# A change to a kernel

A Trainium2 kernel in Tile. Each change is traced through the code before it is run; then its result is given, and at the end why.

## The inputs

From the reference program:

~~~python
D_MODEL = 2048
BATCH = 1
SEQ = 256
DEPTH = 2
GRID_W = 64
CTX_LEN = 256
N_MIXERS = 3
EXPAND = 2
D_BRANCH = EXPAND * D_MODEL
FNET_GROUPS = 16
FNET_GROUP_DIM = D_BRANCH // FNET_GROUPS
ATTN_HEAD_DIM = 64
ATTN_Q_HEADS = D_BRANCH // ATTN_HEAD_DIM
ATTN_KV_HEADS = 8
ATTN_GROUP = ATTN_Q_HEADS // ATTN_KV_HEADS
WINDOW = 128
ATTN_BLOCK = 128
ROPE_BASE = 10000.0
GMLP_CHUNK = 128
GMLP_GROUPS = 16
GMLP_GROUP_DIM = D_BRANCH // GMLP_GROUPS
EPS = 1e-6
NEG_INF = -1e30
kernel_name = 'hybrid_fnet_swa_gmlp_prefix_dit'
_drawn_inputs = setup_inputs
def setup_inputs(seed: int = 0) -> dict:
    key = jax.random.key(seed)
    ks = jax.random.split(key, 18)
    n_of = [len(range(m, DEPTH, N_MIXERS)) for m in range(N_MIXERS)]
    kvw2 = 2 * ATTN_KV_HEADS * ATTN_HEAD_DIM
    def nrm(k, shape, s):
        return jax.random.normal(k, shape, jnp.float32) * s
    return {
        'x': nrm(ks[0], (BATCH, SEQ, D_MODEL), 1.0),
        'c': nrm(ks[1], (BATCH, D_MODEL), 1.0),
        'ctx': nrm(ks[2], (BATCH, CTX_LEN, D_MODEL), 1.0),
        'c_ctx': nrm(ks[3], (D_MODEL,), 1.0),
        'norm_g': 1.0 + nrm(ks[4], (DEPTH, D_MODEL), 0.02),
        'ada_w': nrm(ks[5], (DEPTH, D_MODEL, 3 * D_MODEL), 0.5 * D_MODEL ** -0.5),
        'ada_b': nrm(ks[6], (DEPTH, 3 * D_MODEL), 0.02),
        'w_out': nrm(ks[7], (DEPTH, D_BRANCH, D_MODEL), D_BRANCH ** -0.5),
        'fnet_w_in': nrm(ks[8], (n_of[0], D_MODEL, 2 * D_BRANCH), D_MODEL ** -0.5),
        'fnet_w_mix': nrm(ks[9], (n_of[0], FNET_GROUPS, FNET_GROUP_DIM, FNET_GROUP_DIM), FNET_GROUP_DIM ** -0.5),
        'attn_w_in': nrm(ks[10], (n_of[1], D_MODEL, 2 * D_BRANCH + kvw2), D_MODEL ** -0.5),
        'attn_sink': nrm(ks[11], (n_of[1], ATTN_Q_HEADS), 0.5),
        'gmlp_w_in': nrm(ks[12], (n_of[2], D_MODEL, 3 * D_BRANCH), D_MODEL ** -0.5),
        'gmlp_w_s': nrm(ks[13], (n_of[2], GMLP_GROUPS, GMLP_CHUNK, GMLP_CHUNK), GMLP_CHUNK ** -0.5),
        'gmlp_b_s': 1.0 + nrm(ks[14], (n_of[2], GMLP_GROUPS, GMLP_CHUNK), 0.02),
        'gmlp_ln_g': 1.0 + nrm(ks[15], (n_of[2], D_BRANCH), 0.02),
        'gmlp_ln_b': nrm(ks[16], (n_of[2], D_BRANCH), 0.02),
        'final_g': 1.0 + nrm(ks[17], (D_MODEL,), 0.02),
    }
def setup_inputs(seed=0):
    import zlib
    import numpy as np
    out = dict(_drawn_inputs(seed))
    spreads = {}
    factors = {'ctx': 4.084, 'norm_g': 8.0, 'ada_b': 4.499, 'attn_sink': 8.0, 'final_g': 2.823}
    for name, (base, spread) in spreads.items():
        noise = np.random.default_rng([zlib.crc32(name.encode()), seed]).standard_normal(out[name].shape)
        drawn = base * np.exp(spread * noise) if base else spread * noise
        out[name] = __import__('jax').numpy.asarray(drawn.astype(out[name].dtype))
    for name, factor in factors.items():
        out[name] = (out[name] * factor).astype(out[name].dtype)
    return out
~~~

## The kernel

This version passes the check below. Parts that the changes do not touch are left out, as marked.

~~~python
from contextlib import ExitStack, contextmanager, nullcontext
import numpy as np
import concourse.bass as bass
import concourse.tile as tile
from concourse import mybir
from concourse._compat import with_exitstack
from concourse.masks import make_identity
F32 = mybir.dt.float32
F32R = mybir.dt.float32r
F16 = mybir.dt.float16
AF = mybir.ActivationFunctionType
ALU = mybir.AluOpType
AX = mybir.AxisListType
P = 128
D = 2048
KT = D // P
DB = 4096
NB = DB // P
# ... lines 19 to 26 left out
def tile_dit(ctx: ExitStack, tc: tile.TileContext, a: dict, out: bass.AP):
# ... lines 28 to 30 left out
    rawp = ctx.enter_context(tc.tile_pool(name="raw", bufs=3))
    wsp = ctx.enter_context(tc.tile_pool(name="ws", bufs=6))
# ... lines 33 to 38 left out
    def raw(src, q=None):
        t = rawp.tile([P, D], F32, tag="raw", name="raw")
# ... lines 41 to 44 left out
    def act(dt=F32):
        return actp.tile([P, 512], dt, tag="act", name="act")
# ... lines 47 to 55 left out
        h = wsp.tile([P, 1024], F32R, tag="ws", name="wh")
        l = wsp.tile([P, 1024], F32R, tag="ws", name="wl")
# ... lines 58 to 76 left out
    def bits(dst, src, *ops):
        ops = [(c, op) for op, c in ops] + [(None, None)]
        kw = dict(op0=ops[0][1])
        if ops[1][1] is not None:
# ... lines 81 to 108 left out
    def split16(t, i, up):
        w = wsp.tile([P, 2, 1024], F16, tag="ws", name="wf")
# ... lines 111 to 120 left out
    def rsqrt(pool, src, w, tag, ahead=None, high=None):
# ... lines 122 to 124 left out
        if ahead is None:
# ... lines 126 to 132 left out
        if high is not None:
# ... lines 134 to 161 left out
        m = wsp.tile([P, 8, 127], F32, tag="ws", name="wm")
        fold_end[0] = V.tensor_tensor(m, v[:, :, 0, :], v[:, :, 1, :], op=ALU.subtract).ins
        if g < 2:
            t = wsp.tile([P, 8, 127], F32, tag="ws", name="wp")
# ... lines 166 to 194 left out
    with tc.tile_pool(name="st", reuse_waits="tile", bufs=1, side="right") as st:
# ... lines 196 to 214 left out
        ring = [["raw", -1] for _ in range(3)] + [["raw2", -1], ["raw2", 0]] + [["raw3", -1] for _ in range(2)]
        def raw_st(src, until, slots=7, kind=None):
            slot = min([r for r in ring[:slots] if kind in (None, r[0])], key=lambda r: r[1])
# ... lines 218 to 268 left out
                hl = [wsp.tile([P, 1024], F32R, tag="ws", name=n_) for n_ in ("xh", "xl")]
# ... lines 270 to 334 left out
        def fill_pe(n):
            for _ in range(n):
# ... lines 337 to 343 left out
        def opening_step(p):
# ... lines 345 to 351 left out
            us_ = units.get(p, ())
            fl = fills.get(p, (4, 4))
# ... lines 354 to 358 left out
            elif us_:
                for k in us_:
                    dft_unit(k, (0,))
            elif fl[0]:
# ... lines 363 to 380 left out
            elif p > 6 and fl[1]:
# ... lines 382 to 409 left out
            mt = wsp.tile([P, 2, GD], F32, tag="ws", name="mt")
# ... lines 411 to 436 left out
        wsr = wsp.tile([P, 512], F32, tag="ws", name="wsr")
# ... lines 438 to 450 left out
        spw = wsp.tile([P, 1024], F32R, tag="ws", name="spw")
# ... lines 452 to 485 left out
            l = wsp.tile([P, 8, 127], F32R, tag="ws", name=f"w{nm}l")
            h = wsp.tile([P, 8, 127], F32R, tag="ws", name=f"w{nm}h")
# ... lines 488 to 494 left out
            m = wsp.tile([P, 8, 127], F32, tag="ws", name="wm")
# ... lines 496 to 538 left out
    fd = [dram.tile([P, 512], F32, name=f"fd{b}") for b in range(NB)]
# ... lines 540 to 560 left out
    for g in range(G):
        for j in {13: (8, 9), 14: (10, 11)}.get(g, (g - 5,) if 5 <= g < 13 else ()):
# ... lines 563 to 583 left out
        elif g == 4:
# ... lines 585 to 591 left out
        elif g > 4:
# ... lines 593 to 608 left out
        elif g > 2:
# ... lines 610 to 631 left out
        elif 2 < g < G - 1:
            part(parts[:1])
        elif g == G - 1:
# ... lines 635 to 683 left out
    def ada_jobs():
# ... lines 685 to 703 left out
                                wf = wsp.tile([P, 1024], F32, tag="ws", name="wa")
# ... lines 705 to 710 left out
        while True:
# ... lines 712 to 726 left out
    def scan_loads1(n):
        for j in [next(scans1) for _ in range(n)]:
# ... lines 729 to 735 left out
    def scan_sums():
        while pend:
            t, c = pend.pop(0)
            S.activation(t, t, AF.Square, accum_out=c)
    def scan_loads(n):
        for j in [next(scans) for _ in range(n)]:
# ... lines 742 to 763 left out
    with tc.tile_pool(name="yp", reuse_waits="tile", bufs=32) as ypool:
        ys = []
        for b in range(NB):
            y = ypool.tile([P, 512], F32, tag="y", name="y")
            ys.append(y)
        hs = []
        hs_end = [None] * 3
        def make_hs(k):
            xt = act()
            hs_end[2] = nc.gpsimd.dma_start(xt, a["xT"][:, k, :]).ins
            hl = actp.tile([P, 1024], F16, tag="act", name="act")
# ... lines 775 to 784 left out
        def y_split0(i):
            for j in range(2):
                k = i % 16 * 2 + j
                if k < 28:
                    if i < 16:
                        t = (ypool if k > 1 else actp).tile([P, 1024], F16, tag="y" if k > 1 else "act", name="y")
# ... lines 791 to 796 left out
                last_cast[0] = S.activation(h, ys[k], AF.Copy, scale=up).ins
                last_sub[0] = V.scalar_tensor_tensor(l, ys[k], up, h if k < 28 else h.bitcast(F32), op0=ALU.mult, op1=ALU.subtract).ins
                yy[i, j] = (h, l)
        if True:
            def z_out(b, o, dn):
                y = ys[b]
# ... lines 803 to 807 left out
                if b >= 4:
                    with tc.issue_after(hs_end[0]) if b < 8 else nullcontext():
                        for _ in range(0 if b in (12, 20) else 1):
                            next(ada)
            zt, sc, sb = {}, {}, {4 + i: as_b(nrm[:, 38 + 2 * i : 40 + 2 * i]) for i in range(2)}
            def z_load(b):
                if b < NB:
# ... lines 815 to 817 left out
            o4 = [psum() for _ in range(4)]
# ... lines 819 to 835 left out
            for b in range(4):
                with tc.issue_after(last_dma[0]):
                    nc.sync.dma_start(ys[b], fd[b])
# ... lines 839 to 841 left out
            for b in range(4, NB):
                t, (up_, dn_) = zt.pop(b), sc.pop(b)
                w = [split16(t, i, up_) for i in range(2)]
                with tc.issue_after(last_cast[0]):
                    for i in [i for i in ysq if i < b - 1]:
                        S.activation(ysq.pop(i), ys[i], AF.Square, accum_out=scn[:, 80 + i : 81 + i])
                    scan_sums()
                z_load(b + 2)
                with tc.issue_after(last_dma[0]):
                    nc.sync.dma_start(ys[b], fd[b])
                o = psum()
                for k in range(KT):
                    if k == 1 and b + 1 < NB:
# ... lines 855 to 921 left out
        for i in range(32):
            sw, kg = i // 16, i % 16
            if kg == 0:
                o = [psum() for _ in range(8)]
# ... lines 926 to 929 left out
            if i < 14:
                scan_loads({6: 1, 7: 1, 8: 1, 9: 1}.get(i, 2))
            scan_loads1(w_rate.get(i, 0))
# ... lines 933 to 940 left out
            elif i == 31:
# ... lines 942 to 953 left out
            with tc.issue_after(last_sub[0]):
                for _ in range(ada_rate.get(i, 1)):
                    next(ada)
            edge = kg in (0, 15)
            for j, b in [(j, b) for b in range(8) for j in range(2)] if edge else [(j, b) for j in range(2) for b in range(8)]:
# ... lines 959 to 965 left out
                with tc.issue_after(st_end[0]) if last else nullcontext():
                    e = mm3(o[b], w[j][0][:, q], w[j][1][:, q], *yy[i, j], kg + j == 0, kg * 2 + j == NB - 1)
# ... lines 968 to 1001 left out
    r_ps = [psum()[:, 0:N] for _ in range(2)]
# ... lines 1003 to 1025 left out
    with tc.tile_pool(name="h1", reuse_waits="tile", bufs=12) as h1p:
        hz, zx = [], []
        v01, vs = [], []
        dsc = h1p.tile([P, 8], F32, name="dsc", bufs=1)
        ksc = h1p.tile([P, 7], F32, name="ksc", bufs=1)
        kx, ku, hdn = (ksc[:, c : c + 1] for c in (4, 5, 6))
        sqs1 = h1p.tile([P, 8, 2], F32, name="sqs1", bufs=1)
        ident16 = h1p.tile([P, P], F16, name="ident16", bufs=1)
        S.copy(ident16, ident)
        kT = []
        with tc.tile_pool(name="kvp", reuse_waits="tile", bufs=2) as kvp:
# ... lines 1037 to 1039 left out
            for k in range(KT):
                if k % 2 == 0:
                    zx.append(h1p.tile([P, 1024], F16, tag="h1", name="hzx"))
                z2 = zx[k // 2][:, k % 2 * 512 : k % 2 * 512 + 512], kvp.tile([P, 512], F16, tag="hz", name="hz", bufs=16)
# ... lines 1044 to 1069 left out
            def loads2(n):
                for j in [next(scans1) for _ in range(n)]:
# ... lines 1072 to 1074 left out
            o = [[psum() for _ in range(2)] for _ in range(4)]
# ... lines 1076 to 1131 left out
            dn = [actp.tile([P, 4, 2, 64], F32, tag="act", name="dn") for _ in range(2)]
            for i in range(2):
                V.tensor_scalar(dn[i].bitcast(I32), ex[:, i * N : (i + 1) * N].rearrange("p (h d) -> p h d", d=64).unsqueeze(2).broadcast_to([P, 4, 2, 64]), 23, None, op0=ALU.logical_shift_left)
            for tb in range(4):
                t = vs[tb][0]
                va = actp.tile([P, 8, P], F16, tag="act", name="v")
# ... lines 1138 to 1142 left out
        def layer1_f32(sl):
            xt = [sl.tile([P, D], F32, name=f"xt{tb}") for tb in range(2)]
            hT = sl.tile([P, KT, N], F32, name="hT")
            yT = sl.tile([P, NB, N], F32, name="yT")
# ... lines 1147 to 1156 left out
                n = rawp.tile([P, D], F32, tag="raw", name="raw")
# ... lines 1158 to 1164 left out
                pT = wsp.tile([P, 4, N], F32, tag="ws", name="pT")
# ... lines 1166 to 1171 left out
                    S.activation(p, o, AF.Exp, bias=m[:, 0:1], scale=-1.0, accum_out=m[:, 1:2])
                    S.activation(m[:, 2:3], m[:, 0:1], AF.Exp, bias=sink[:, h : h + 1])
                    V.scalar_tensor_tensor(m[:, 1:2], m[:, 1:2], 1.0 / PS, m[:, 2:3], op0=ALU.mult, op1=ALU.add)
                    V.reciprocal(m[:, 1:2], m[:, 1:2])
                    V.tensor_scalar(p, p, m[:, 1:2], 1.0 / PS, op0=ALU.mult, op1=ALU.mult)
                    o = psum()
                    for kb in range(4):
                        PE.transpose(o[:, kb * P : (kb + 1) * P], p[:, kb * P : (kb + 1) * P], ident)
                    S.copy(pT[:, :, tb * P : (tb + 1) * P], o.rearrange("p (k c) -> p k c", k=4))
                for kb in range(4):
                    PE.matmul(oo, v[:, kb], pT[:, kb], start=kb == 0, stop=kb == 3)
            for hk in range(8):
                oq = [psum() for _ in range(2)]
                for kg in range(4):
                    w = raw(a["wq"][hk, kg])
                    for k in range(kg * 4, kg * 4 + 4):
                        for tb in range(2):
                            PE.matmul(oq[tb], hT[:, k, tb * P : (tb + 1) * P], w[:, k % 4 * 512 : k % 4 * 512 + 512], start=k == 0, stop=k == KT - 1)
                qT = wsp.tile([P, 4, N], F32, tag="ws", name="qT")
                for tb in range(2):
                    qr = act()
                    roped(qr, oq[tb], tb, actp, "act", tab=tab)
                    o = psum()
                    for j in range(4):
                        PE.transpose(o[:, j * P : (j + 1) * P], qr[:, j * P : (j + 1) * P], ident)
                    S.copy(qT[:, :, tb * P : (tb + 1) * P], o.rearrange("p (j c) -> p j c", j=4))
                two = actp.tile([P, 4, 2, 64], F32, tag="act", name="two")
                for i in range(2):
                    V.tensor_copy(two[:, :, i], kv[0][:, :, hk * 64 : hk * 64 + 64])
                o = psum()
                for t in range(4):
                    PE.transpose(o[:, t * P : (t + 1) * P], two[:, t].rearrange("p i c -> p (i c)"), ident)
                kT = act()
                S.copy(kT, o)
                for j in range(4):
                    b = hk * 4 + j
                    oo, oz = psum()[:, 0:N], psum()[:, 0:N]
                    for hh in range(2):
                        r = slice(hh * 64, hh * 64 + 64)
                        head(2 * b + hh, r, qT[:, j], kT, kv[1][:, :, hk * 64 : hk * 64 + 64], oo[r])
                    w = raw(a["wz1"][b])
                    for k in range(KT):
                        PE.matmul(oz, w[:, k * P : (k + 1) * P], hT[:, k], start=k == 0, stop=k == KT - 1)
                    t = act()[:, 0:N]
                    S.activation(t, oz, AF.Tanh, scale=0.5)
                    V.scalar_tensor_tensor(t, t, 1.0, oz, op0=ALU.add, op1=ALU.mult)
                    V.scalar_tensor_tensor(yT[:, b], oo, 0.5, t, op0=ALU.mult, op1=ALU.mult)
            row = raw(gated.broadcast_to([P, D]))
            for nm, kn, c0, cn in (("wo1a", 4, 0, 1), ("wo1b", 2, 512, 2), ("wo1c", 4, 1536, 1)):
                o = [[psum() for _ in range(cn)] for _ in range(2)]
                for kg in range(NB // kn):
                    w = wsp.tile([P, 1024], F32, tag="ws", name="w"), wsp.tile([P, 1024], F32, tag="ws", name="w")
                    for i in range(2):
                        nc.sync.dma_start(w[i], a[nm][kg][:, i * 1024 : i * 1024 + 1024])
                    for k in range(kg * kn, kg * kn + kn):
                        for tb in range(2):
                            for c in range(cn):
                                q = (k % kn * cn + c) * 512
                                PE.matmul(o[tb][c], yT[:, k, tb * P : (tb + 1) * P], w[q // 1024][:, q % 1024 : q % 1024 + 512], start=k == 0, stop=k == NB - 1)
                for tb in range(2):
                    for c in range(cn):
                        q = slice(c0 + c * 512, c0 + c * 512 + 512)
                        t = act()
                        V.tensor_tensor(t, o[tb][c], row[:, q], op=ALU.mult)
                        V.tensor_tensor(xt[tb][:, q], xt[tb][:, q], t, op=ALU.add)
            row = raw(a["fg"].broadcast_to([P, D]))
            for tb in range(2):
                n = rawp.tile([P, D], F32, tag="raw", name="raw")
                S.activation(n, xt[tb], AF.Square, accum_out=s1[:, tb : tb + 1])
                V.scalar_tensor_tensor(xt[tb], xt[tb], rsqrt(sl, s1[:, tb : tb + 1], 1, f"t{tb}"), row, op0=ALU.mult, op1=ALU.mult)
                nc.sync.dma_start(out[tb * P : (tb + 1) * P], xt[tb])
        y1 = []
        raw1, fin = [None], []
        oA, kg1, yh = [], [0], []
        with tc.tile_pool(name="at", reuse_waits="tile", bufs=2) as at:
            kk, qq, obs, szs = {}, {}, {}, {}
# ... lines 1248 to 1258 stand in the diff
            uw, uy, ub, dn1 = (yq[:, c : c + 1] for c in (22, 23, 24, 25))
            def y_sums(n):
                while ynext[0] < n:
                    j = ynext[0]
                    ynext[0] += 1
                    S.activation(act(), y1[j], AF.Square, accum_out=yq[:, j : j + 1])
            def out_scale():
                o = psum()
                for c, i, st in ((0, 16, True), (0, 17, False), (1, 18, True)):
                    PE.matmul(o[:, c : c + 1], ones.broadcast_to([P, P]), yq[:, i : i + 1], start=st, stop=i > 16)
                V.tensor_scalar(yq[:, 28:30], o[:, 0:2], 2.0**-70, None, op0=ALU.max)
                V.tensor_scalar(yq[:, 20:22].bitcast(I32), yq[:, 28:30].bitcast(I32), 24, 23, op0=ALU.logical_shift_right, op1=ALU.logical_shift_left)
                V.tensor_scalar(yq[:, 22:24].bitcast(I32), yq[:, 20:22].bitcast(I32), -1.0, 204.0 * 2**23, op0=ALU.mult, op1=ALU.add)
                V.tensor_tensor(ub, uw, uy, op=ALU.mult)
                V.tensor_scalar(dn1.bitcast(I32), yq[:, 20:21].bitcast(I32), yq[:, 21:22].bitcast(I32), -27.0 * 2**23, op0=ALU.add, op1=ALU.add)
            yf = {}
            def y_half(j):
                t = (h1p if j < 8 else fin[0]).tile([P, 1024], F16, tag="h1" if j < 8 else "yf", name="yf", bufs=12 if j < 8 else 4)
                S.activation(t[:, 0:512], y1[j], AF.Copy, scale=uy)
                V.scalar_tensor_tensor(t[:, 512:1024], y1[j], uy, t[:, 0:512], op0=ALU.mult, op1=ALU.subtract)
                for i in range(2):
                    yf[j * 2 + i] = t[:, i * N : i * N + N], t[:, 512 + i * N : 512 + i * N + N]
            def y_parts(k):
                return yf[k] if k < 24 else (yh[k][:, 0:N], yh[k][:, N : 2 * N])
            def w_scaled(t, i):
                h, l = (wsp.tile([P, 1024], F32R, tag="ws", name=n_) for n_ in ("wh", "wl"))
                src = t[:, i * 1024 : (i + 1) * 1024]
                last_cast[0] = S.activation(h, src, AF.Copy, scale=ub).ins
# ... lines 1287 to 1293 stand in the diff
                return r
            turned = [None, None]
            def k_turn(hp):
                o = psum()
                for tb in range(4):
                    PE.transpose(o[:, tb * P : (tb + 1) * P], kr[tb][:, hp * P : (hp + 1) * P], ident)
                t = act()
                S.activation(t, o, AF.Copy, scale=ku)
                kT.append(t)
            def d_turn(half):
                o = psum()
                for j in range(4):
                    PE.transpose(o[:, j * P : (j + 1) * P], dn[half][:, j].rearrange("p c d -> p (c d)"), ident)
                V.tensor_scalar(dsc[:, half * 4 : half * 4 + 4], o[:, 0::P], dnk, dnk, op0=ALU.mult, op1=ALU.mult)
            def prep_kk(hk):
                kkh = at.tile([P, 512], F16, tag="kkh", name="kkh")
                kkl = at.tile([P, 512], F16, tag="kkl", name="kkl")
                b = (hk % 2) * 64
                src = kT[hk // 2][b : b + 64, :]
                for c in (0, 64):
                    S.copy(kkh[c : c + 64, :], src)
                for c in (0, 64):
                    (GP if hk else V).tensor_tensor(kkl[c : c + 64, :], src, kkh[b : b + 64, :], op=ALU.subtract)
                kk[hk] = (kkh, kkl)
            def q_squares(hk, oq):
                sq = at.tile([P, 2, 3], F32, tag="sq", name="sq")
                qt = at.tile([P, 8, 2, P], F16, tag="qt", name="qt")
                qq[hk] = qt, sq[:, :, 2]
                qw[hk] = oq, sq, [act(), act()]
                for tb in range(2):
                    S.activation(act(), oq[tb], AF.Square, scale=dnk, accum_out=sqs1[:, hk, tb : tb + 1])
            def q_scale(hk):
                x, up, sc = (qw[hk][1][:, :, c] for c in range(3))
                V.tensor_scalar(x, sqs1[:, hk], 2.0**-70, None, op0=ALU.max)
                V.tensor_scalar(x.bitcast(I32), x.bitcast(I32), 24, 23, op0=ALU.logical_shift_right, op1=ALU.logical_shift_left)
                V.tensor_scalar(up.bitcast(I32), x.bitcast(I32), -1.0, 204.0 * 2**23, op0=ALU.mult, op1=ALU.add)
                V.tensor_scalar(sc.bitcast(I32), x.bitcast(I32), kx.bitcast(I32), -30.0 * 2**23 - 2.0**31, op0=ALU.add, op1=ALU.add)
            def q_rope(hk, tb):
                roped(qw[hk][2][tb], qw[hk][0][tb], tb, actp, "act")
            def q_high(hk, tb):
                f = fqs[hk, tb] = actp.tile([P, 1024], F16, tag="act", name="fq")
                S.activation(f[:, 0:512], qw[hk][2][tb], AF.Copy, scale=qw[hk][1][:, tb, 1:2])
            def q_parts(hk, tb):
                qt, qr, up = qq[hk][0], qw[hk][2][tb], qw[hk][1][:, tb, 1:2]
                f = fqs.pop((hk, tb))
                V.scalar_tensor_tensor(f[:, 512:1024], qr, up, f[:, 0:512], op0=ALU.mult, op1=ALU.subtract)
                if hk:
                    nc.sync.dma_start_transpose(qt[:, :, tb, :], f)
                else:
                    pe_turn(qt, f, tb)
            def pe_turn(ft, f, tb):
                o = pp.tile([P, 8, P], F16, tag="ps", name="ps")
                for j in range(8):
                    pe_last[0] = PE.transpose(o[:, j, :], f[:, j * P : (j + 1) * P], ident16).ins
                return (S.copy if tb == 0 else V.tensor_copy)(ft[:, :, tb, :], o).ins
            pe_last, chain = [None], {}
            @contextmanager
            def in_order():
                traced = nc.cur_bb.bb.instructions
                n = len(traced)
                yield
                for i in traced[n:]:
                    if i.engine in (last_cast[0].engine, last_sub[0].engine, sp_engine):
# ... lines 1357 to 1375 stand in the diff
                    return at.tile([P, w], dt, tag="wx", name="wx", bufs=2)
                return wsp.tile([P, w], dt, tag="ws", name="wf")
            def cast(r):
                if r < len(srcs):
                    j = r % 4 if r < 8 else (r - 8) % 5
                    if j < 4:
                        parts = [(wtile(j, D, F16), wtile(j, D, F16), slice(0, D))]
                    else:
                        parts = [(actp.tile([P, 1024], F16, tag="act", name="wa"), actp.tile([P, 1024], F16, tag="act", name="wa"), slice(c, c + 1024)) for c in (0, 1024)]
                    for h, _, q in parts:
                        last_cast[0] = S.activation(h, rt[r][:, q], AF.Copy, scale=upk).ins
                    wt[r] = parts
            def sub_part(h, l, src):
                last_sub[0] = V.scalar_tensor_tensor(l, src, upk, h, op0=ALU.mult, op1=ALU.subtract).ins
            def sub(r, i=None):
                if r < len(srcs):
                    w = wt[r]
                    if i is None:
                        for h, l, q in w:
                            sub_part(h, l, rt[r][:, q])
                    else:
                        c = slice(i * 1024, i * 1024 + 1024)
                        h, l = w[i][0:2] if len(w) > 1 else (t[:, c] for t in w[0][0:2])
                        sub_part(h, l, rt[r][:, c])
                    if i != 0:
                        load(r + 3)
            def o_split(u):
                n = ulist[u][1]
                h, l = (wtile(n, 1024, F32R) for _ in range(2))
                split(h, l, rt[len(srcs) + n // 2][:, n % 2 * 1024 : n % 2 * 1024 + 1024])
                wt["o", n] = h, l
                if n % 2:
                    load(len(srcs) + n // 2 + 3)
            def emit_unit(p):
                if p >= len(ulist):
                    return
                kind, n, i = ulist[p]
                with tc.issue_after(pe_last[0]) if pe_last[0] else nullcontext():
                    if kind == "o":
                        if n == 0:
                            oA.extend([psum(), psum()])
                        h, l = wt.pop(("o", n))
                        for j in range(2):
                            pe_last[0] = o1_step(n * 2 + j, oA, *(t[:, j * 512 : (j + 1) * 512] for t in (h, l)))
                        return
                    w = wt[p // 2]
                    h, l = (t[:, 0:1024] if len(w) > 1 else t[:, p % 2 * 1024 : p % 2 * 1024 + 1024] for t in w[p % len(w)][0:2])
                    if kind == "q":
                        if i == 0:
                            oq_[n] = [psum(), psum()]
                        for j in range(2):
                            k = i * 2 + j
                            q = slice(j * 512, (j + 1) * 512)
                            for tb in range(2):
                                t = hz[k][0]
                                pe_last[0] = mm3(oq_[n][tb], t[:, tb * P : (tb + 1) * P], t[:, N + tb * P : N + (tb + 1) * P], h[:, q], l[:, q], k == 0, k == KT - 1)
                    else:
                        if (n % 2, i) == (0, 0):
                            oz_[n // 2] = psum()
                        o = oz_[n // 2][:, n % 2 * N : n % 2 * N + N]
                        for k in range(i * 8, i * 8 + 8):
                            q = slice((k % 8) * P, (k % 8 + 1) * P)
                            t = hz[k][0]
                            pe_last[0] = mm3(o, h[:, q], l[:, q], t[:, 0:N], t[:, N : 2 * N], k == 0, k == KT - 1)
            def gate(m):
                th = at.tile([P, 512], F32, tag="th", name="th", bufs=3)
                S.activation(th, oz_[m], AF.Tanh, scale=hdn)
                V.scalar_tensor_tensor(th, th, 1.0, oz_.pop(m), op0=ALU.add, op1=ALU.mult)
                szs[m] = th
            def emit_y(m):
                y1.append(act())
                V.scalar_tensor_tensor(y1[m], obs.pop(m), dsc[:, m // 2 : m // 2 + 1], szs.pop(m), op0=ALU.mult, op1=ALU.mult)
            def stage_s(b):
                hk, j = b // 4, b % 4
                kkh, kkl = kk[hk]
                qt, sc = qq[hk]
                pt = {}
                mx, sm, es = (at.tile([P, 2, 2], F32, tag=n_, name=n_) for n_ in ("mx", "sm", "es"))
                so = {}
                for tb in range(2):
                    for hh in range(2):
                        so[hh, tb] = psum()
                    for n, (jj, kx_) in enumerate(((j, kkh), (4 + j, kkh), (j, kkl))):
                        for hh in range(2):
                            r = slice(hh * 64, hh * 64 + 64)
                            pe_last[0] = PE.matmul(so[hh, tb], qt[r, jj, tb, :], kx_[r, :], start=n == 0, stop=n == 2).ins
                    for hh in range(2):
                        o = so[hh, tb]
                        V.tensor_tensor_reduce(o, o, mask[:, tb, :], sc[:, tb : tb + 1], nsink[:, 2 * b + hh : 2 * b + hh + 1], ALU.add, ALU.min, mx[:, hh, tb : tb + 1])
                for tb in range(2):
                    for hh in range(2):
                        pt[hh, tb] = at.tile([P, 512], F32, tag="p", name="p", bufs=4)
                        S.activation(pt[hh, tb], so[hh, tb], AF.Exp, bias=mx[:, hh, tb : tb + 1], scale=-1.0, accum_out=sm[:, hh, tb : tb + 1])
                for hh in range(2):
                    S.activation(es[:, hh], mx[:, hh], AF.Exp, bias=sink[:, 2 * b + hh : 2 * b + hh + 1])
                yield
                V.scalar_tensor_tensor(sm, sm, 1.0 / PS, es, op0=ALU.mult, op1=ALU.add)
                V.reciprocal(sm, sm)
                yield
                ft = [at.tile([P, 8, 2, P], F16, tag="ft", name="ft", bufs=4) for _ in range(2)]
                fs = {}
                for tb in range(2):
                    for hh in range(2):
                        if b < 31:
                            f = at.tile([P, 1024], F16, tag="f", name="f", bufs=4)
                        else:
                            f = actp.tile([P, 1024], F16, tag="act", name="f")
                            fs[hh, tb] = f
                        s1 = sm[:, hh, tb : tb + 1]
                        fa = S.activation(f[:, 0:512], pt[hh, tb], AF.Copy, scale=s1).ins
                        f_last[:] = fa, V.scalar_tensor_tensor(f[:, 512:1024], pt[hh, tb], s1, f[:, 0:512], op0=ALU.mult, op1=ALU.subtract).ins
                        if b < 31:
                            nc.sync.dma_start_transpose(ft[hh][:, :, tb, :], f)
                yield ft, fs
            def stage_o(blk, pair):
                hk = blk // 4
                if blk % 2 == 0:
                    obs[blk // 2] = psum()
                oo = obs[blk // 2][:, blk % 2 * N : blk % 2 * N + N]
                steps = [(kb, c, j) for kb in range(4) for c, j in ((0, kb), (64, kb), (0, 4 + kb))]
                for n, (kb, c, j) in enumerate(steps):
                    for hh, ft in enumerate(pair):
                        pe_last[0] = PE.matmul(oo[hh * 64 : hh * 64 + 64, :], v01[kb][:, hk, c : c + 64], ft[:, j, :, :].rearrange("p t q -> p (t q)"), start=n == 0, stop=n == len(steps) - 1).ins
            qw, fqs = {}, {}
            for r in range(3):
                load(r)
            for r in range(7):
                cast(r)
                sub(r)
                emit_unit(r * 2)
                if r == 1:
                    for hp in range(4):
                        k_turn(hp)
                if r == 2:
                    for half in range(2):
                        d_turn(half)
                    with tc.issue_after(last_cast[0]):
                        prep_kk(0)
                emit_unit(r * 2 + 1)
                if r == 3:
                    q_squares(0, oq_[0])
                    q_rope(0, 0)
                    q_scale(0)
                    q_rope(0, 1)
            for tb in range(2):
                q_high(0, tb)
                q_parts(0, tb)
# ... lines 1523 to 1535 stand in the diff
                            st_ = stage_s(b)
# ... lines 1537 to 1550 stand in the diff
                    elif p + 4 < len(ulist) :
                        o_split(p + 4)
                    if b < 32:
# ... lines 1554 to 1565 stand in the diff
                        cast(ahead[0])
# ... lines 1567 to 1580 stand in the diff
                    if b % 2 and 4 < b < 28:
                        y_sums(min((b - 3) // 2, 12))
                    for u in range(2, 4 if b < 32 else 1):
                        emit_unit(p + u)
                    if b == 29:
                        with tc.issue_after(pe_last[0]):
                            out_scale()
                    if b:
                        ft, fs = pts.pop(b - 1)
                        if fs:
                            with tc.issue_after(pe_last[0]):
                                for (hh, tb), f in fs.items():
                                    turned[tb] = pe_turn(ft[hh], f, tb)
                            emit_unit(p + 1)
                        with tc.issue_after(pe_last[0]):
                            stage_o(b - 1, ft)
                    if b == 32:
                        for u in range(p + 2, len(ulist)):
                            emit_unit(u)
# ... lines 1600 to 1606 stand in the diff
            nc.gpsimd.dma_start(gbc, gated.broadcast_to([P, D]))
            x2 = [[], []]
            def x2_load(c):
                for tb in range(2):
                    x2[tb].append(act())
                    nc.gpsimd.dma_start(x2[tb][c], x1d[tb, :, c * 512 : (c + 1) * 512])
            x2_load(0)
            fg = fp.tile([P, D], F32, name="fg")
            nc.gpsimd.dma_start(fg, a["fg"].broadcast_to([P, D]))
            ss = fp.tile([P, 9], F32, name="ss")
            sum_end = [None]
            def evac(tb, cb, o, c0=0, c1=512, col=None, square=True):
                col = tb * 4 + cb if col is None else col
                q, qx = slice(cb * 512 + c0, cb * 512 + c1), slice(c0, c1)
                t, x = act()[:, 0 : c1 - c0], x2[tb][cb][:, qx]
                V.tensor_tensor(t, o[:, qx], gbc[:, q], op=ALU.mult)
                sum_end[0] = V.tensor_tensor(x, x, t, op=ALU.add).ins
                if square:
                    S.activation(t, x, AF.Square, accum_out=ss[:, col : col + 1])
# ... lines 1626 to 1632 stand in the diff
                S.activation(gbc[:, 512:], gbc[:, 512:], AF.Copy, scale=dn1)
                for tb in range(2):
                    evac(tb, 0, oA[tb])
            smp = [act() for _ in range(2)]
            for d, w in zip(smp, (a["wq"].rearrange("h g p c -> p (h g) c"), a["wz1"].rearrange("n p c -> p n c"))):
                nc.gpsimd.dma_start(d.rearrange("p (n c) -> p n c", c=16), w[:, :, 0:16])
            def check():
                m = fp.tile([P, 64], F32, name="wm")
                c = fp.tile([P, 4], F32, name="ck")
                for i, d in enumerate(smp):
                    S.activation(d, d, AF.Square)
                    V.tensor_reduce(m[:, i * 32 : i * 32 + 32], d.rearrange("p (n c) -> p n c", c=16), axis=AX.X, op=ALU.add)
                for j in range(12, 16):
                    S.activation(act(), y1[j], AF.Square, accum_out=yq[:, j : j + 1])
                V.tensor_reduce(c[:, 0:1], yq[:, 0:16], axis=AX.X, op=ALU.add)
                V.tensor_reduce(c[:, 1:2], sqs1.rearrange("p h t -> p (h t)"), axis=AX.X, op=ALU.add)
                V.tensor_tensor(c[:, 0:1], c[:, 0:1], c[:, 1:2], op=ALU.add)
                V.tensor_scalar(c[:, 0:1], c[:, 0:1], 0.0, 0.0, op0=ALU.mult, op1=ALU.is_equal)
                o = psum()
                PE.matmul(o[:, 0:64], ones.broadcast_to([P, P]), m, start=True, stop=True)
                PE.matmul(o[:, 64:65], ones.broadcast_to([P, P]), c[:, 0:1], start=True, stop=True)
                V.tensor_reduce(c[:, 2:3], o[:, 0:64], axis=AX.X, op=ALU.min)
                V.tensor_scalar(c[:, 2:3], c[:, 2:3], upk, upk, op0=ALU.mult, op1=ALU.mult)
                V.tensor_scalar(c[:, 3:4], o[:, 64:65], float(P), None, op0=ALU.is_equal)
                V.scalar_tensor_tensor(fine, c[:, 2:3], 2048.0, c[:, 3:4], op0=ALU.is_ge, op1=ALU.mult)
            o = [[psum() for _ in range(2)] for _ in range(2)]
            for kg in range(16):
                if kg == 2:
                    first_rest()
                t = raw(a["wo1b"][kg])
                with tc.issue_after((turned if kg else f_last)[0]), tc.issue_after((turned if kg else f_last)[1]):
                    w = [split16(t, i, uw) if kg < 12 else w_scaled(t, i) for i in range(2)]
                if kg + 3 < 12:
                    with tc.issue_after(last_cast[0]), tc.issue_after(last_sub[0]):
                        y_half(kg + 3)
                if kg in (3, 5, 7):
                    x2_load(kg // 2)
                for j in range(2):
                    k = kg * 2 + j
                    wh, wl = w[j]
                    for tb in range(2):
                        for c in range(2):
                            q = slice(c * 512, (c + 1) * 512)
                            mm3(o[tb][c], *(t[:, tb * P : (tb + 1) * P] for t in y_parts(k)), wh[:, q], wl[:, q], k == 0, k == NB - 1)
            for tb in range(2):
                for c in range(2):
                    evac(tb, 1 + c, o[tb][c])
            o = [psum() for _ in range(2)]
            def step(k, tb, wh, wl, q=slice(0, 512), first=0, last=NB - 1):
                mm3(o[tb][:, q], *(t[:, tb * P : (tb + 1) * P] for t in y_parts(k)), wh[:, q], wl[:, q], k == first, k == last)
            def finish(tb):
                s2, v, t2, r = (fp.tile([P, 1], F32, tag=n_, name=n_, bufs=2) for n_ in ("s2", "fv", "ft", "fr"))
                n = 3 + tb
                with tc.issue_after(sum_end[0]):
                    V.tensor_reduce(s2, ss[:, tb * 4 : tb * 4 + n], axis=AX.X, op=ALU.add)
                V.tensor_scalar(s2, s2, D * EPS, None, op0=ALU.add)
                last = ss[:, tb * 4 + n : tb * 4 + n + 1]
                GP.tensor_tensor(v, last, s2, op=ALU.add)
                GP.tensor_tensor(r, v, mhalf[:, 0:1], op=ALU.pow)
                V.tensor_tensor(t2, r, r, op=ALU.mult)
                V.scalar_tensor_tensor(t2, t2, -0.5 * D**0.5, v, op0=ALU.mult, op1=ALU.mult)
                V.scalar_tensor_tensor(r, t2, 1.5 * D**0.5, r, op0=ALU.add, op1=ALU.mult)
                wide = rawp.tile([P, D], F32, tag="raw", name="wide")
                for c, c0, c1 in ((2, 0, 256), (0, 0, 512), (2, 256, 512), (3, 0, 512), (1, 0, 512)):
                    t = x2[tb][c][:, c0:c1]
                    q = slice(c * 512 + c0, c * 512 + c1)
                    if c == 3:
                        V.scalar_tensor_tensor(wide[:, q], t, r, fg[:, q], op0=ALU.mult, op1=ALU.mult)
                        q = slice(1280, D)
                        t = wide[:, q]
                    elif c == 2:
                        o_ = wide[:, q] if c0 else t
                        V.tensor_scalar(o_, t, r, None, op0=ALU.mult)
                        if c0:
                            continue
                    else:
                        S.activation(t, t, AF.Copy, scale=r)
                    (nc.scalar if tb and c == 1 else nc.sync).dma_start(out[tb * P : (tb + 1) * P, q], t)
            held = []
            for kg in range(8):
# ... lines 1713 to 1717 left out
                else:
                    w = []
                    for i in range(2):
                        if kg * 2 + i < 13:
                            for j in range(2):
# ... lines 1723 to 1730 left out
                                hl = actp.tile([P, 1024], F16, tag="act", name="wf")
# ... lines 1732 to 1746 left out
            for k, w in held[:-4]:
                step(k, 1, *w, last=NB - 5)
            evac(1, 3, o[1], square=False)
            for h in range(2):
                q = slice(h * 256, h * 256 + 256)
                o[1] = psum()
                for k, w in held[-4:]:
                    step(k, 1, *w, q, NB - 4)
# ... lines 1755 to 1793 left out
def _layout(i):
# ... lines 1795 to 1820 left out
    m["wz"] = ac(wf[:, DB + 512 :].reshape(KT, P, NB - 4, P).transpose(2, 1, 0, 3).reshape(NB - 4, P, D))
# ... lines 1822 to 1829 left out
    m["wz1"] = ac(wa[:, DB + 1024 :].reshape(KT, P, NB, P).transpose(2, 1, 0, 3).reshape(NB, P, D))
    w1 = i["w_out"][1]
    for nm, c0, kn, cn in (("wo1a", 0, 4, 512), ("wo1b", 512, 2, 1024), ("wo1c", 1536, 4, 512)):
        m[nm] = ac(w1[:, c0 : c0 + cn].reshape(NB // kn, kn, P, cn).transpose(0, 2, 1, 3).reshape(NB // kn, P, D))
# ... lines 1834 to 1837 left out
def kernel(**inputs):
# ... lines 1839 to 1843 left out
    aps = {k: nc.dram_tensor(f"in_{k}", v.shape, F32, kind="ExternalInput").ap() for k, v in arrays.items()}
    out = nc.dram_tensor("out_0", _OUT, F32, kind="ExternalOutput").ap()
# ... lines 1846 to 1849 left out
~~~

## The check

Each version is built for the chip and then run in the instruction-level simulator with its race detector on. The run must end, and the outputs must be finite and agree with the reference within bounds. A version can fail by a data race, a semaphore race, a deadlock, NaN or inf, wrong values, a read of memory that it has not written, or a refusal by the build. The simulator fills memory that was never written with NaN and refuses most reads of bytes that still belong to an earlier tile. Tile gives a tile its slot at its first write; tiles of one tag take their slots in the order in which the code first writes them, while other ready work may be reordered; a deadlock over slots is found when the kernel is built.

## Change 1, to the kernel above

~~~diff
--- before.py
+++ after.py
@@ -1248,11 +1248,11 @@
             def w1_next():
                 n = kg1[0]
                 kg1[0] += 1
-                if n % 2 == 0:
+                if n % 2 == 0 or raw1[0] is None:
                     raw1[0] = raw(a["wo1a"][n // 2])
                 return half_split(raw1[0], n % 2)
             def y_split(k):
-                t = act(F32R) if k < 8 else (h1p if k < 28 else fin[0]).tile([P, 512], F32R, tag="h1" if k < 28 else "ys", name="ys", bufs=12 if k < 28 else 4)
+                t = act(F32R) if k < 8 else (h1p if k < 30 else fin[0]).tile([P, 512], F32R, tag="h1" if k < 30 else "ys", name="ys", bufs=12 if k < 30 else 2)
                 split(t[:, 0:N], t[:, N : 2 * N], y1[k // 2][:, (k % 2) * N : (k % 2 + 1) * N], GP if k < 24 else V)
                 yh.append(t)
             ynext, f_last = [0], [None, None]
@@ -1273,7 +1273,7 @@
                 V.tensor_scalar(dn1.bitcast(I32), yq[:, 20:21].bitcast(I32), yq[:, 21:22].bitcast(I32), -27.0 * 2**23, op0=ALU.add, op1=ALU.add)
             yf = {}
             def y_half(j):
-                t = (h1p if j < 8 else fin[0]).tile([P, 1024], F16, tag="h1" if j < 8 else "yf", name="yf", bufs=12 if j < 8 else 4)
+                t = (h1p if j < 6 else fin[0]).tile([P, 1024], F16, tag="h1" if j < 6 else "yf", name="yf", bufs=12 if j < 6 else 6)
                 S.activation(t[:, 0:512], y1[j], AF.Copy, scale=uy)
                 V.scalar_tensor_tensor(t[:, 512:1024], y1[j], uy, t[:, 0:512], op0=ALU.mult, op1=ALU.subtract)
                 for i in range(2):
@@ -1287,7 +1287,7 @@
                 last_sub[0] = V.scalar_tensor_tensor(l, src, ub, h.bitcast(F32), op0=ALU.mult, op1=ALU.subtract).ins
                 return h, l
             def o1_step(k, os_, wh, wl):
-                while len(yh) <= min(k + 4, NB - 1) and (len(yh) < 28 or fin):
+                while len(yh) <= min(k + 4, NB - 1) and (len(yh) < 30 or fin):
                     y_split(len(yh))
                 for tb in range(2):
                     r = mm3(os_[tb], yh[k][:, tb * P : (tb + 1) * P], yh[k][:, N + tb * P : N + (tb + 1) * P], wh, wl, k == 0, k == NB - 1)
@@ -1357,19 +1357,19 @@
                         if i.engine in chain:
                             tc.add_manual_dep(i, chain[i.engine], mybir.DependencyInfo(mybir.DependencyClass.NoSync, mybir.DependencyReason.DATA), reason="issue_after")
                         chain[i.engine] = i.name
-            srcs = [("q", 0, i) for i in range(4)]
+            srcs = [("q", 0, i) for i in range(4)] + [("z", i, 0) for i in range(2)]
             for hk in range(8):
                 for j in range(2):
                     srcs += [("q", hk + 1, j * 2 + i) for i in range(2) if hk < 7]
-                    srcs += [("z", hk * 4 + j * 2 + i, 0) for i in range(2)]
+                    srcs += [("z", hk * 4 + j * 2 + i + 2, 0) for i in range(2) if hk * 2 + j < 15]
             zend = {(r * 2 + 1 - 14) // 4: n // 2 for r, (kind, n, _) in enumerate(srcs) if kind == "z" and n % 2}
-            ulist = [(kind, n, i * 2 + j) for kind, n, i in srcs for j in range(2)] + [("o", n, 0) for n in range(14)]
+            ulist = [(kind, n, i * 2 + j) for kind, n, i in srcs for j in range(2)] + [("o", n, 0) for n in range(15)]
             wq_, rt, wt, oq_, oz_ = {}, {}, {}, {}, {}
             def load(r):
                 if r < len(srcs):
                     kind, n, i = srcs[r]
                     rt[r] = raw(a["wq"][n, i] if kind == "q" else a["wz1"][n])
-                elif r < len(srcs) + 7:
+                elif r < len(srcs) + 8:
                     rt[r] = raw(a["wo1a"][r - len(srcs)])
             def wtile(j, w, dt):
                 if j % 4 == 3:
@@ -1523,13 +1523,14 @@
             for r in (7, 8):
                 cast(r)
                 sub(r)
+            gate(0)
             cast(9)
             pts, ahead = {}, [10]
             for b in range(33):
                 p = 14 + 4 * b
                 hk = b // 4
                 with in_order():
-                    if b % 4 == 2 and hk < 7:
+                    if b % 4 == 3 and hk < 7:
                         q_high(hk + 1, 1)
                     if b < 32:
                         with tc.issue_after(pe_last[0]):
@@ -1537,14 +1538,14 @@
                             next(st_)
                     if b % 2 and b > 2:
                         emit_y((b - 3) // 2)
-                    if b % 4 == 2 and hk < 7:
+                    if b % 4 == 3 and hk < 7:
                         q_parts(hk + 1, 0)
                         q_parts(hk + 1, 1)
                     if p + 4 < 128 and b % 2 == 0:
                         sub(ahead[0] - 1, 0)
                     if b < 32:
                         next(st_)
-                    while len(yh) < {27: 6, 28: 12, 29: 16, 30: 20, 31: 28}.get(b, 0):
+                    while len(yh) < {27: 8, 28: 14, 29: 18, 30: 24, 31: 30}.get(b, 0):
                         y_split(len(yh))
                     if p + 4 < 128:
                         sub(ahead[0] - 1, None if b % 2 else 1)
@@ -1554,12 +1555,12 @@
                         pts[b] = next(st_)
                     for u in range(2 if b < 32 else 1):
                         emit_unit(p + u)
-                    if b % 4 == 1 and hk < 7:
+                    if b % 4 == 2 and hk < 7:
                         q_squares(hk + 1, oq_[hk + 1])
                     if b in zend:
                         gate(zend[b])
                     if p + 4 < 128:
-                        for _ in range((1, 0, 1, 2)[b % 4]):
+                        for _ in range((2, 1, 0, 1)[b % 4]):
                             cast(ahead[0])
                             sub(ahead[0])
                             ahead[0] += 1
@@ -1567,14 +1568,14 @@
                         ahead[0] += 1
                     for u in range(max(p + 5, 128), min(p + 8, len(ulist))):
                         o_split(u)
-                    if b % 4 == 1 and hk < 7:
+                    if b % 4 == 2 and hk < 7:
                         q_rope(hk + 1, 0)
                         q_scale(hk + 1)
                         q_rope(hk + 1, 1)
                         q_high(hk + 1, 0)
                     if b % 4 == 1 and hk < 7:
                         prep_kk(hk + 1)
-                    while len(yh) < {29: 20, 30: 24}.get(b, 0):
+                    while len(yh) < {28: 16, 29: 22, 30: 28}.get(b, 0):
                         y_split(len(yh))
                     if b == 28:
                         V.tensor_reduce(yq[:, 18:19], yq[:, 0:12], axis=AX.X, op=ALU.add)
@@ -1600,7 +1601,7 @@
                         for j in range(3):
                             y_half(j)
                         emit_y(15)
-            kg1[0] = 14
+            kg1[0] = 15
         with tc.tile_pool(name="fin", reuse_waits="tile", bufs=1) as fp:
             fin.append(fp)
             gbc = fp.tile([P, D], F32, name="gbc")
@@ -1626,7 +1627,7 @@
                 if cb < 3:
                     GP.tensor_tensor(x, x, fg[:, q], op=ALU.mult)
             def first_rest():
-                for k in range(28, NB, 2):
+                for k in range(30, NB, 2):
                     w = w1_next()
                     for i in range(2):
                         o1_step(k + i, oA, *(t[:, i * 512 : (i + 1) * 512] for t in w))
~~~

### Trace

1. The hunks, in order.
   - `w1_next`: also loads when `raw1[0] is None` (tag `raw`).
   - `y_split`: the `h1` range grows from k<28 to k<30, and `ys` drops from 4 to 2 buffers.
   - `y_half`: `h1` for j<6 (was 8), and `yf` rises from 4 to 6 buffers.
   - `o1_step`: limit 30.
   - `srcs`: z0 and z1 come right after q0. There are 15 `o` units, and `load` gets one more tile.
   - Main loop: `gate(0)` before it, query preparation one block later, a new cast rhythm, larger `y_split` targets.
   - `kg1[0] = 15`, and `first_rest` starts at 30.

2. Unit list. `srcs` holds 4 + 2 + 28 + 30 = 64 entries, as before, so units 0..127 are q/z and 128..142 are `o`. z pair m sits at r = 4m+4 and 4m+5 for m up to 14, and pair 15 at r = 62, 63. Every z index 0..31 appears once, because `if hk * 2 + j < 15` drops only the non-existent pair 16.

3. Are the gates placed after their units? Pair 0 is r = 4, 5, units 8..11, emitted inside `for r in range(7)`. Its `zend` key is (11-14)//4 = -1, never reached by b, so the explicit `gate(0)` supplies it. Pair 1 has r=9, key 1. Units 18, 19 are the first two at b=1 (p=18) and come before `gate(zend[b])`. Pair 14 gates at b=27 and pair 15 at b=28 (units 126, 127 at p=126). `emit_y(0)` at b=3 finds `szs[0]`. `th` has three buffers: at b=2m-1, `emit_y(m-2)` precedes `gate(m)`, leaving two live. At b=28 tiles 13, 14 and 15 are live, which is exactly three. Closed.

4. Are queries ready? q(hk+1) has r = 6+8hk, 7+8hk, 10+8hk and 11+8hk. The last pair is units 20+16hk..23+16hk, that is b=4hk+1 (u=2,3) and b=4hk+2 (u=0,1). `q_squares` now stands at b%4==2 after those two, and `q_parts` at b%4==3. `stage_s` first reads that `qt` at b=4hk+4. `qt` and `sq` have two buffers, and the tile from two heads earlier was last read at b=4hk-1. The shift is consistent.

5. PSUM. An oz bank of pairs 1 to 14 now lives from the second half of even b to its gate at odd b. At b=4hk+1 the banks are four `so`, two oq, one oz and one obs: 8 in all. The former peak, at even b, had the same members. `emit_y` frees obs in the same odd block, before the new obs is first written by `stage_o`. oq(hk+1) is read out by `q_rope` at b=4hk+2, before the next oq starts at b=4hk+3, u=2. At the end, oA (2) + so (4) + obs (1) is unchanged. No cycle appears.

6. Cast rhythm. `ahead` starts a group of four blocks at 10+8k. With (2,1,0,1) plus the trailing `cast`, it becomes 13, 15, 16, 18 (+8k). Block b emits r = 2b+7 and 2b+8.
   - At b=2 r = 11, 12 are needed, and 12 was subtracted at the top of b=1. At b=3, r = 13, 14 are needed, and 14 was subtracted at b=2.
   - Slots: the furthest cast at b=0 is r=12 with 8..11 resident. r=11 takes `wx` from r=7, whose units 14, 15 were emitted just above. From r=13 on, an r that takes `ws` or `wx` needs r-5 released, and at b=4k that is at most 7+8k, emitted at u=0,1. At b=4k+1 cast 14+8k, where it takes `ws` or `wx`, needs 9+8k, also u=0,1.
   - Loads: `sub(r)` calls `load(r + 3)`, so rt[13] exists from `sub(10)` before `cast(13)`.
   - End: `cast(64)` and `sub(64)` do nothing, and loads 64..66 come from subs 61..63. Closed.

7. The fifteenth output unit. `o_split(142)` is called at b=31 (p+4 = 142 < 143). n=14 reads rt[71], loaded after n=9 since 71 < 64+8; n=11 asks for 72 and gets nothing. `wtile(14)` takes two of the six `ws` slots, those of n=10, whose unit 138 is emitted later at b=31. Does that close a loop? Unit 138 needs wt("o",10) and yh[20], yh[21], all written earlier, and an earlier PE instruction through `issue_after`. It needs nothing after the split. Unit 142 is emitted at b=32 by `range(2 if b < 32 else 1)`, using yh[28] and yh[29] made at b=31 from y1[14], which `emit_y(14)` writes earlier in that block. `fin` is still empty, so `(len(yh) < 30 or fin)` stops the while.

8. The remainder. `kg1[0] = 15` gives n=15, which is odd; `raw1[0]` is None, so wo1a[7] is loaded and half 1 is split. That is k = 30, 31, which `first_rest` runs once. wo1a has 32/4 = 8 tiles, so index 7 is legal. `y_split(30)` and `y_split(31)` take the two `ys` buffers.

9. `h1` slots, 12 in all. zx holds 8 (KT=16, one per two k) until units 126 and 127.
   - At b=28 the first loop reaches 14, so k=8..11 take the four free slots and k=12, 13 must wait for zx tiles. Unit 126 reads hz[0..7], and it is emitted later in b=28.
   - Is this a deadlock? Unit 126 needs wt[63] (cast at b=26, sub at b=27), its existing oz bank, and PE order after `stage_s(28)`. None of these follows `y_split(12)` on ACT, DVE, GP or SP. `in_order` chains only the engines of `last_cast[0]` and `last_sub[0]` and SP, never PE, so PE runs on and releases the slots.

10. Later `h1` trips.
    - b=28 lower loop: 14, 15; b=29: 16, 17 and then 18..21. Tiles 20 and 21 need the slots of 8 and 9, released by unit 132, which is emitted at the end of b=29.
    - Unit 132's weights were split at b=28 and its yh is older, so that wait also ends.
    - b=30: 22, 23 after unit 133, then 24..27 after units 134, 135. b=31: 28, 29 after unit 136.
    - Sources: 22..27 need y1 up to 13, written at b=29. b=31 needs y1[14].
    - Afterwards yh[24..29] pins 6 slots and `y_half` 0..5 takes 6: exactly 12. `yf` serves j=6..11 with 6 buffers. In `fin`, 6+2 tiles of 2 KiB replace 4+4, so the space is equal.

11. `act` tiles. Eight yh tiles now exist at b=27 (was six), together with r=62's four `wa` tiles. `wa` is freed by units 124, 125 at b=27, which need only earlier writes and a PSUM bank released by earlier reads. At b=26 the q tiles overlap `wa` of r=62, about three more tiles than the former b=25. The pool's buffer count is left out, so this total cannot be formed.

12. Data bounds. `y_parts` still uses k<24 from `yf` and `yh` above. `w_scaled` still begins at kg=12, so the F16/F32R pairing is unchanged. The chain and `issue_after` edges all point to earlier instructions.

13. Weighing. No stale read, missing key or double use was found. The riskiest new access is the first write of yh tiles 12, 13, 20 and 21 into full `h1` slots. It closes because `emit_unit` orders its work only behind `pe_last[0]` and earlier weights. The remaining doubt is the unseen size of `act`. A pass is forecast.

Verdict before the run: it passes the check (chance of passing: 77 in 100).

### Result

The version passed the check. It also gave the right result on a Trainium2 chip.

## Why change 1 passed

A near version deadlocked:

~~~text
DeadlockException: Deadlock detected!
Tile yf_17071 (needed by I-17072, InstActivation from kernel.py::1277) is waiting for a slot of tag 'h1' of pool 'h1' (bufs=12); all of that tag's slots are held by yf_16891, yf_16894, yf_16897, yf_16931, yf_16966, yf_17036, ys_16621, ys_16624, ys_16627, ys_16630, ys_16718, ys_16721.
Tile wf_17287 (needed by I-17288, InstActivation from kernel.py::112) is waiting for a slot of tag 'ws' of pool 'ws' (bufs=6); all of that tag's slots are held by wf_17178, wf_17181, wf_17213, wf_17216, wf_17252, wf_17255.
[cut]
~~~

From that version to this one:

~~~diff
--- before.py
+++ after.py
@@ -1274,5 +1274,5 @@
             yf = {}
             def y_half(j):
-                t = (h1p if j < 8 else fin[0]).tile([P, 1024], F16, tag="h1" if j < 8 else "yf", name="yf", bufs=12 if j < 8 else 4)
+                t = (h1p if j < 6 else fin[0]).tile([P, 1024], F16, tag="h1" if j < 6 else "yf", name="yf", bufs=12 if j < 6 else 6)
                 S.activation(t[:, 0:512], y1[j], AF.Copy, scale=uy)
                 V.scalar_tensor_tensor(t[:, 512:1024], y1[j], uy, t[:, 0:512], op0=ALU.mult, op1=ALU.subtract)
~~~

The place that the message names is tag `h1`, 12 slots, at the end of the kernel. `y_split` now puts k=8..29 there. `y_parts` reads k≥24 straight from `yh`, so `yh[24]` to `yh[29]` hold 6 slots through the `wo1b` loop and the later `step` calls. `y_half` with j<6 adds 6: 12 of 12, and j=6..11 use the six `yf` buffers of `fin`. The kernel before the change balanced differently: `yh[24..27]` plus eight halves, 4+8=12.

The near version kept j<8, which asks for 6+8=14. The message lists six `ys` tiles and six `yf` tiles as holders, and a seventh `yf` waiting: `y_half(6)`, called at kg=3. The holders are still needed by later matmuls, so no slot returns. The waiting `wf` is likely knock-on: its six `ws` holders, probably the weights of kg=6 to 8, wait for matmuls that need the missing half.

The rule comes from the code's `bufs=12` and the message: tiles of one tag still to be read by work that cannot run before the new tile is written, together with that tile, cannot exceed its slots. Space in `fin` stays level: 4+4 and 6+2 tiles of 2 KiB both make 16 KiB. The near version never became a program. This version passed on the chip.

The trace in hindsight. The forecast was right. Step 10 decided it: "yh[24..29] pins 6 slots and `y_half` 0..5 takes 6: exactly 12", the sum that the near version breaks. Step 13 named tiles 12, 13, 20 and 21 as the riskiest writes; the near run shows `y_half` as the place with no slack, though step 10 had closed it. Step 11 rests on the left-out size of pool `act`, and its "about three more tiles" is an estimate; the pass settles that the build fits and finds no cycle there, not the exact count. Step 7 rests on `wtile`, which is printed in the kernel: 14 % 4 is 2, so n=14 takes `ws`, as the step says.

To carry over. When a change moves more long-lived tiles onto a shared tag, add up every tile of that tag that later work still reads and that cannot be released before the new tile is written, whichever helper allocates it, with the new tile itself, and check that the sum does not exceed the tag's slots; if they are already full, as `h1` was here, one cure is that the other users of the tag shrink by the same number or its `bufs` grows.
